# A change to a kernel

A Trainium2 kernel in Tile for eight cores. Each change is traced through the code before it is run; then its result is given, and at the end why.

## The inputs

From the reference program:

~~~python
D_MODEL = 1024
BATCH = 1
SEQ = 256
DEPTH = 2
D_RNN = D_MODEL
N_LRU_BLOCKS = 8
LRU_BLOCK = D_RNN // N_LRU_BLOCKS
CONV_WIDTH = 4
CONV_PAD_LEFT = 1
LRU_C = 8.0
HEAD_DIM = 64
HEADS_PER_GROUP = 4
WINDOWS = (128, 512, 2048)
DILATIONS = (1, 4, 16)
N_GROUPS = len(WINDOWS)
N_ATT_HEADS = N_GROUPS * HEADS_PER_GROUP
ATT_WIDTH = N_ATT_HEADS * HEAD_DIM
ATT_OUT = HEADS_PER_GROUP * HEAD_DIM
ROT_DIM = HEAD_DIM // 4
ROPE_THETA = 500000.0
BAND_BLOCK = 64
N_BRANCHES = 2
IN_WIDTH = 2 * D_RNN + 3 * ATT_WIDTH + N_BRANCHES * D_MODEL
D_FF = 2816
N_EXPERTS = 8
TOP_K = 2
D_EXPERT = 3584
N_DENSE = (DEPTH + 1) // 2
N_MOE = DEPTH // 2
RMS_EPS = 1e-6
kernel_name = "hybrid_rglru_dilated_attn_moe_encoder"
_drawn_inputs = setup_float32
def setup_float32(seed: int = 0) -> dict:
    key = jax.random.key(0)
    ks = jax.random.split(key, 24)
    f32 = jnp.float32
    def nrm(k, shape, fan_in):
        return jax.random.normal(k, shape, f32) * (fan_in ** -0.5)
    u = jax.random.uniform(ks[10], (DEPTH, 2, D_RNN), f32, 0.9, 0.999)
    a0 = u ** (1.0 / LRU_C)
    lru_lambda = jnp.log(a0) - jnp.log1p(-a0)
    return {
        "x": jax.random.normal(ks[0], (BATCH, SEQ, D_MODEL), f32),
        "norm_mix_g": 1.0 + 0.02 * jax.random.normal(ks[1], (DEPTH, D_MODEL), f32),
        "w_in": nrm(ks[2], (DEPTH, D_MODEL, IN_WIDTH), D_MODEL),
        "conv_w": nrm(ks[3], (DEPTH, CONV_WIDTH, D_RNN), CONV_WIDTH),
        "conv_b": 0.02 * jax.random.normal(ks[4], (DEPTH, D_RNN), f32),
        "w_rgate": nrm(ks[5], (DEPTH, 2, N_LRU_BLOCKS, LRU_BLOCK, LRU_BLOCK), LRU_BLOCK),
        "b_rgate": 0.02 * jax.random.normal(ks[6], (DEPTH, 2, D_RNN), f32),
        "w_igate": nrm(ks[7], (DEPTH, 2, N_LRU_BLOCKS, LRU_BLOCK, LRU_BLOCK), LRU_BLOCK),
        "b_igate": 0.02 * jax.random.normal(ks[8], (DEPTH, 2, D_RNN), f32),
        "lru_lambda": lru_lambda,
        "w_proj_lru": nrm(ks[11], (DEPTH, D_RNN, D_MODEL), D_RNN),
        "w_proj_att": nrm(ks[12], (DEPTH, ATT_OUT, D_MODEL), ATT_OUT),
        "w_out": nrm(ks[13], (DEPTH, D_MODEL, D_MODEL), D_MODEL),
        "norm_ffn_g": 1.0 + 0.02 * jax.random.normal(ks[14], (DEPTH, D_MODEL), f32),
        "w_dense_gate": nrm(ks[15], (N_DENSE, D_MODEL, D_FF), D_MODEL),
        "w_dense_up": nrm(ks[16], (N_DENSE, D_MODEL, D_FF), D_MODEL),
        "w_dense_down": nrm(ks[17], (N_DENSE, D_FF, D_MODEL), D_FF),
        "w_router": nrm(ks[18], (N_MOE, D_MODEL, N_EXPERTS), D_MODEL),
        "w_exp_gate": nrm(ks[19], (N_MOE, N_EXPERTS, D_MODEL, D_EXPERT), D_MODEL),
        "w_exp_up": nrm(ks[20], (N_MOE, N_EXPERTS, D_MODEL, D_EXPERT), D_MODEL),
        "w_exp_down": nrm(ks[21], (N_MOE, N_EXPERTS, D_EXPERT, D_MODEL), D_EXPERT),
        "final_norm_g": 1.0 + 0.02 * jax.random.normal(ks[22], (D_MODEL,), f32),
    }
def setup_float32(seed=0):
    import zlib
    import numpy as np
    out = dict(_drawn_inputs(seed))
    spreads = {}
    factors = {'b_rgate': 3.326, 'b_igate': 2.945, 'final_norm_g': 2.824}
    for name, (base, spread) in spreads.items():
        noise = np.random.default_rng([zlib.crc32(name.encode()), seed]).standard_normal(out[name].shape)
        drawn = base * np.exp(spread * noise) if base else spread * noise
        out[name] = __import__('jax').numpy.asarray(drawn.astype(out[name].dtype))
    for name, factor in factors.items():
        out[name] = (out[name] * factor).astype(out[name].dtype)
    return out
def setup_inputs():
    return {k: jnp.asarray(v).astype(jnp.bfloat16) for k, v in setup_float32(0).items()}
~~~

## The kernel

This version passes the check below. Parts that the changes do not touch are left out, as marked.

~~~python
import numpy as np
from concourse import mybir
import concourse.bass as bass
BF = mybir.dt.bfloat16
F32 = mybir.dt.float32
I32 = mybir.dt.int32
U32 = mybir.dt.uint32
ACTF = mybir.ActivationFunctionType
ALU = mybir.AluOpType
AX = mybir.AxisListType
G8 = [list(range(8))]
ALL = ("core_a", "core_b", "hbm")
EPS = 1e-6
WINDOW = 4.0
def input_shard_spec():
    return {
        "conv_w": (None, None, ALL),
        "conv_b": (None, ALL),
        "w_rgate": (None, None, ALL, None, None),
        "b_rgate": (None, None, ALL),
        "w_igate": (None, None, ALL, None, None),
        "b_igate": (None, None, ALL),
# ... lines 23 to 35 left out
    }
def _tables():
    pos = np.arange(256, dtype=np.float32)
    inv = (np.float32(500000.0) ** (-np.arange(0, 16, 2, dtype=np.float32) / np.float32(16))).astype(np.float32)
# ... lines 40 to 64 left out
class Arena:
    def __init__(self, pool, start, size):
        self.pool, self.at, self.end = pool, start, start + size
    def tile(self, shape, dt, name):
        n = int(np.prod(shape[1:])) * (2 if dt == BF else 4)
        n = (n + 31) // 32 * 32
        t = self.pool.tile(list(shape), dt, name=name, offset=self.at)
        self.at += n
        assert self.at <= self.end, (name, self.at, self.end)
        return t
def kernel(tc, ins, outs):
# ... lines 76 to 82 left out
    with (
# ... lines 84 to 87 left out
        tc.psum_pool(name="pst", bufs=1) as PST,
        tc.psum_pool(name="psx", bufs=1) as PX,
    ):
        KB = 1024
        mm = nc.tensor.matmul
        order = tc.manual_schedule(
            engines={mybir.EngineType.PE, mybir.EngineType.Activation, mybir.EngineType.DVE}
        )
        spid = nc.sync.partition_id()
        tpid = nc.tensor.partition_id()
        loads = []
        def load(dst, src):
            i = nc.sync.dma_start(out=dst, in_=src)
            seg = 2 * int(dst.shape[-1])
            cost = 2 * int(np.prod(dst.shape)) / 330e3 * max(1.0, 512 / seg)
            flight = cost
            for j in range(len(loads) - 1, -1, -1):
                flight += loads[j][1]
                if flight > WINDOW:
                    tc.add_manual_dep(
# ... lines 108 to 115 left out
        ident = C.tile([128, 128], BF, name="ident")
        identf = C.tile([128, 128], F32, name="identf")
        tab = C.tile([128, 384], BF, name="tab")
        tri, iota = tab[:, 0:128], tab[:, 128:384]
        ones = C.tile([128, 128], BF, name="ones")
        core = C.tile([128, 98], F32, name="core")
        NROW = 24
        prow = C.tile([NROW, 128], BF, name="prow")
        par = C.tile([128, NROW], F32, name="par")
        pay = C.tile([128, 146], F32, name="pay")
        xnG = C.tile([128, 8, 146], F32, name="xnG")
        R0 = Arena(M, 56 * KB, 56 * KB)
        RD = Arena(M, 112 * KB, 56 * KB)
        RX = Arena(M, 168 * KB, 27 * KB)
        def wset(a, l):
            return dict(
                xy=a.tile([128, 8, 2, 128], BF, f"wxy{l}"),
                gg=a.tile([128, 8, 2, 128], BF, f"wgg{l}"),
                q=a.tile([128, 8, 256], BF, f"wq{l}"),
                q0=a.tile([128, 8, 64], BF, f"wq0{l}"),
                gate=a.tile([128, 4, 128], BF, f"wgate{l}"),
                pl=a.tile([128, 8, 128], BF, f"wpl{l}"),
                pa=a.tile([64, 4, 128], BF, f"wpa{l}"),
                o=a.tile([128, 8, 128], BF, f"wo{l}"),
            )
        W0 = wset(R0, 0)
        fg = R0.tile([128, 8, 352], BF, "fg")
        fu = R0.tile([128, 8, 352], BF, "fu")
        fd = R0.tile([128, 3, 1024], BF, "fd")
        def rset(a1, a2, l):
            return dict(
                rx=a1.tile([128, 2, 8, 64], BF, f"rx{l}"),
                att=a1.tile([64, 8, 128], BF, f"attG{l}"),
                xg=a1.tile([128, 8, 130], F32, f"xgG{l}"),
                lru=a2.tile([128, 8, 256], BF, f"lruG{l}"),
                m=a2.tile([128, 8, 256], BF, f"mG{l}"),
            )
        GR0 = rset(R0, R0, 0)
        xT = [R0.tile([128, 256], F32, "xT0")] + [C.tile([128, 256], F32, name=f"xT{i}") for i in range(1, 4)]
        W1 = wset(RX, 1)
        GR1 = rset(RD, RX, 1)
        frx = RD.tile([128, 8, 256], BF, "frx")
        mask = RD.tile([128, 512], BF, "mask")
        mask0, maskd = mask[:, 0:256], mask[:, 256:512].rearrange("p (g f) -> p g f", g=2)
        convd = RD.tile([128, 8, 128], BF, "convd")
        actbase = RD.at
        x = ins["x"][0]
        xn = [M.tile([128, 1024], BF, name=f"xn{t}", offset=t * 2 * KB) for t in range(2)]
        xs = [M.tile([128, 1024], BF, name=f"xs{t}", offset=(5 + 2 * t) * KB) for t in range(2)]
        prow0 = C.tile([8, 128], BF, name="prow0")
        nc.sync.dma_start(out=ident[:], in_=d_id[:, :])
        for t in range(2):
            load(xn[t][:], x[t * 128 : (t + 1) * 128, :])
        nc.sync.dma_start(out=core[:], in_=d_core[bass.ds(spid, 1), :, :].rearrange("o p f -> (o p) f"))
        nc.scalar.dma_start(out=prow0[:], in_=ins["norm_mix_g"][0].rearrange("(k p) -> k p", p=128))
        wr = C.tile([128, 8], BF, name="wr")
        wrf = C.tile([128, 8], F32, name="wrf")
        gfr = C.tile([1, 256], BF, name="gfr")
        def small_loads():
            sd = nc.sync.dma_start
            sd(out=gfr[:, 128:256], in_=ins["norm_mix_g"][1:2, bass.ds(spid * 128, 128)])
            sd(out=wr[:], in_=ins["w_router"][0])
        def load_w(W, l):
            w = ins["w_in"][l].rearrange("(k p) f -> p k f", p=128)
            H = (slice(0, 4), slice(4, 8))
# ... lines 181 to 219 left out
        ed = ins["w_exp_down"][0, 0].rearrange("(k p) f -> p k f", p=128)
        def load_gu(src, dst):
            for qt in range(8):
                for k in range(8):
                    c = slice(qt * 448, qt * 448 + 448)
                    load(dst[:, k, c], src[:, k, c])
        with order:
            mhalf = C.tile([128, 2], F32, name="mhalf")
            nc.vector.memset(mhalf[:], -0.5)
            warm = C.tile([128, 1], F32, name="warm")
            epst = C.tile([128, 1], F32, name="epst")
            nc.vector.memset(epst[:], 1024 * EPS)
            two = C.tile([128, 1], F32, name="two")
            nc.vector.memset(two[:], 2.0)
            nc.scalar.preload_act_table_set("natural_log_exp_and_others")
            def rsqrt(o, i):
                nc.vector.tensor_scalar(o, i, 1024 * EPS, None, ALU.add)
                nc.gpsimd.tensor_tensor(o, o, mhalf[:, 0 : o.shape[-1]], ALU.pow)
            nc.vector.memset(ones[:], 1.0)
            def keep_warm(n):
                ps = PA.tile([128, 512], F32, name="pa")
                for _ in range(n):
                    mm(ps[:], lhsT=ones[:], rhs=ones[:].unsqueeze(1).to_broadcast([128, 4, 128]), start=True, stop=True)
            keep_warm(4)
            A = Arena(M, actbase, 168 * KB - actbase)
            hT = A.tile([128, 8, 256], BF, "hT")
            act_after_hn = A.at
            rr = C.tile([128, 8], F32, name="rr")
            pp0 = PST.tile([128, 1024], BF, name="tp")
            nc.tensor.transpose(pp0[:, 0:8], prow0[:], ident[0:8, 0:8])
            gm0 = C.tile([128, 8], F32, name="gm0")
            nc.vector.tensor_scalar(gm0[:], pp0[:, 0:8], 32.0, None, ALU.mult)
# ... lines 252 to 254 left out
            for t in range(2):
                pt = PA.tile([128, 512], F32, name="pa")[:].bitcast(BF)
                for k in range(8):
                    nc.tensor.transpose(pt[:, k * 128 : (k + 1) * 128], xn[t][:, k * 128 : (k + 1) * 128], ident[:])
                nc.vector.tensor_tensor(
                    hT[:, 0:6, t * 128 : (t + 1) * 128],
# ... lines 261 to 268 left out
            rsqrt(rr[:, 2:4], rr[:, 0:2])
            def conv_diag(l):
                for j in range(4 * l, 4 * l + 4):
                    nc.gpsimd.tensor_scalar(convd[:, j, :], ident[:], par[:, j : j + 1], None, ALU.mult)
            g32 = C.tile([128, 3], F32, name="g32")
            hb = C.tile([128, 8], F32, name="hb")
            sp = C.tile([128, 3, 4], F32, name="sp")
            sp4 = C.tile([128, 4], F32, name="sp4")
            gfin = C.tile([128, 128], F32, name="gfin")
            def params_a():
                pp = PST.tile([128, 1024], BF, name="tp")
                nc.tensor.transpose(pp[:, 0:NROW], prow[:], ident[0:NROW, 0:NROW])
                nc.vector.tensor_copy(par[:], pp[:, 0:NROW])
                conv_diag(0)
            def params_b():
                nc.vector.tensor_scalar(hb[:], par[:, 10:18], 0.5, None, ALU.mult)
                lam = par[:, 18:22]
                nc.scalar.activation(out=sp[:, 0, :], in_=lam, func=ACTF.Abs)
                nc.scalar.activation(out=sp[:, 1, :], in_=sp[:, 0, :], func=ACTF.Exp, scale=-1.0)
                nc.scalar.activation(out=sp[:, 1, :], in_=sp[:, 1, :], func=ACTF.Ln, bias=1.0)
                nc.scalar.preload_act_table_set("exp_and_others")
                nc.vector.tensor_scalar(sp[:, 2, :], lam, -1.0, 0.0, ALU.mult, ALU.max)
                nc.vector.tensor_tensor(sp[:, 0, :], sp[:, 1, :], sp[:, 2, :], ALU.add)
                nc.vector.tensor_scalar(sp4[:], sp[:, 0, :], 4.0, None, ALU.mult)
            def late_params():
                nc.vector.tensor_scalar(g32[:, 0:2], par[:, 22:24], 32.0, None, ALU.mult)
                nc.vector.tensor_copy(wrf[:], wr[:])
                nc.vector.tensor_copy(identf[:], ident[:])
                pgf = PX.tile([128, 512], F32, name="px")
                mm(pgf[:, 0:128], lhsT=ones[0:1, :], rhs=gfr[:, 0:128], start=True, stop=True)
                mm(pgf[:, 128:129], lhsT=gfr[:, 128:256], rhs=ones[0:1, 0:1], start=True, stop=True)
                nc.vector.tensor_scalar(g32[:, 2:3], pgf[:, 128:129], 32.0, None, ALU.mult)
                nc.vector.tensor_scalar(gfin[:], pgf[:, 0:128], 32.0, None, ALU.mult)
                conv_diag(1)
                po = PST.tile([128, 1024], BF, name="tp")
                for t in range(2):
                    nc.tensor.transpose(po[:, t * 128 : (t + 1) * 128], xn[t][:, bass.ds(tpid * 128, 128)], ident[:])
                nc.scalar.copy(xT[0][:], po[:, 0:256])
            wg = M.tile([128, 8, 3584], BF, name="wg", offset=0)
            load_gu(eg, wg)
            def rows_to_cols_a(rst, A):
                dg = A.tile([128, 2, 2, 128], BF, "dg")
                for t in range(2):
                    nc.vector.tensor_scalar(dg[:, 0, t, :], ident[:], rst[:, t : t + 1], None, ALU.mult)
                for t in range(2):
                    nc.vector.scalar_tensor_tensor(dg[:, 1, t, :], ident[:], rst[:, t : t + 1], dg[:, 0, t, :], ALU.mult, ALU.subtract)
                return dg
            def rows_to_cols_b(dg):
                pr2 = PX.tile([128, 512], F32, name="px")
                for i in range(2):
                    mm(pr2[:, 0:256], lhsT=ones[:], rhs=dg[:, i, :, :].rearrange("p t f -> p (t f)"), start=i == 0, stop=i == 1)
                return pr2
            def rows_to_cols(rst, A):
                pr2 = rows_to_cols_b(rows_to_cols_a(rst, A))
                rb = A.tile([128, 256], F32, "rb")
                nc.scalar.copy(rb[:], pr2[:, 0:256])
                return rb
            def finish_stats(R, A):
                rs = A.tile([128, 4], F32, "rs")
                nc.vector.tensor_reduce(rs[:, 0:2], R["xg"][:, :, 128:130].rearrange("p r s -> p s r"), axis=AX.X, op=ALU.add)
                rsqrt(rs[:, 2:4], rs[:, 0:2])
                return rs[:, 2:4]
            def mixer(l, W, R, cc, sems, hT, xin, xout, gnext):
                A = Arena(M, act_after_hn, 168 * KB - act_after_hn)
                rst = rr[:, 2:4] if l == 0 else finish_stats(R, A)
                rx = R["rx"]
                snd = A.tile([128, 4, 2, 2, 64], BF, "snd")
                pqs = []
                for t in range(2):
                    pq = PA.tile([128, 512], F32, name="pa")
# ... lines 339 to 345 left out
                rb = A.tile([128, 256], F32, "rb")
# ... lines 347 to 351 left out
                for t in range(2):
# ... lines 353 to 355 left out
                    m1 = A.tile([128, 4, 16], F32, f"m1{t}")
                    m2 = A.tile([128, 4, 2, 8], F32, f"m2{t}")
# ... lines 358 to 370 left out
                px = PA.tile([128, 512], F32, name="pa")
                for k in range(8):
                    mm(px[:, 0:256], lhsT=W["xy"][:, k, 0, :], rhs=hT[:, k, :], start=k == 0, stop=k == 7)
                py = PA.tile([128, 512], F32, name="pa")
                def y_part(ks):
                    for k in ks:
                        mm(py[:, 0:256], lhsT=W["xy"][:, k, 1, :], rhs=hT[:, k, :], start=k == 0, stop=k == 7)
                if l == 1:
                    y_part(range(8))
                p0 = PA.tile([128, 512], F32, name="pa")
                for k in range(8):
                    mm(p0[:, 0:64], lhsT=hT[:, k, bass.ds((tpid % 2) * 128, 128)], rhs=W["q0"][:, k, :], start=k == 0, stop=k == 7)
                ro = A.tile([128, 2], F32, "ro")
# ... lines 384 to 386 left out
                xp = A.tile([128, 264], BF, "xp")
                nc.gpsimd.memset(xp[:, 0:1], 0.0)
                nc.gpsimd.memset(xp[:, 257:264], 0.0)
                nc.vector.tensor_tensor(xp[:, 1:257], px[:, 0:256], rb[:], ALU.mult)
                ge3 = A.tile([128, 256], F32, "ge3")
                if l == 0:
# ... lines 393 to 395 left out
                q0 = A.tile([128, 64], BF, "q0")
                q0s = A.tile([128, 64], F32, "q0s")
                nc.scalar.activation(out=q0s[:], in_=p0[:, 0:64], func=ACTF.Copy, scale=ro[:, 1:2])
                r1 = A.tile([128, 16], F32, "r1")
                r2 = A.tile([128, 2, 8], F32, "r2")
# ... lines 401 to 405 left out
                pc = PA.tile([128, 512], F32, name="pa")
# ... lines 407 to 410 left out
                xc = A.tile([128, 256], BF, "xc")
                xcf = A.tile([128, 256], F32, "xcf")
                nc.scalar.activation(out=xc[:], in_=pc[:, 0:256], func=ACTF.Identity, bias=par[:, 8 + l : 9 + l])
                nc.vector.tensor_scalar(xcf[:], pc[:, 0:256], par[:, 8 + l : 9 + l], None, ALU.add)
                pg = PSS.tile([128, 1024], F32, name="ps")
                for j in range(4):
                    mm(pg[:, j * 256 : (j + 1) * 256], lhsT=W["gate"][:, j, :], rhs=xc[:], start=True, stop=True)
                if l == 0:
                    y_part(range(4, 8))
                tg_at = A.at
                tg = A.tile([128, 4, 256], F32, "tgate")
# ... lines 422 to 426 left out
                ge = A.tile([128, 3, 256], F32, "ge")
# ... lines 428 to 430 left out
                la = A.tile([128, 2, 256], F32, "la")
# ... lines 432 to 436 left out
                av = A.tile([128, 2, 256], F32, "av")
                th = A.tile([128, 2, 256], F32, "th")
                e2 = A.tile([128, 2, 256], F32, "e2")
# ... lines 440 to 444 left out
                pt = PST.tile([128, 1024], BF, name="tp")
                qk = A.tile([128, 6, 128], BF, "qk")
                nc.tensor.transpose(pt[:, 0:128], rx[:, 0, 0:2, :].rearrange("p a d -> p (a d)"), ident[:])
                for t in range(2):
                    nc.tensor.transpose(pt[:, (2 + t) * 128 : (3 + t) * 128], rx[:, t, 3:5, :].rearrange("p a d -> p (a d)"), ident[:])
                    nc.tensor.transpose(pt[0:64, (4 + t) * 128 : (5 + t) * 128], rx[:, t, 2, :], ident[:])
                nc.tensor.transpose(pt[0:64, 128:256], q0[:], ident[:])
                ix = A.tile([128, 2, 256], F32, "ix")
                nc.vector.scalar_tensor_tensor(
# ... lines 454 to 459 left out
                S = PSS.tile([128, 1024], F32, name="ps")
                Sv = S[:, 0:768].rearrange("p (g f) -> p g f", g=3)
                mm(S[:, 0:256], lhsT=ident[:], rhs=mask0, start=True, stop=False, skip_group_check=True)
                mm(S[:, 256:512], lhsT=ident[:], rhs=maskd[:, 0:1, :].to_broadcast([128, 2, 128]), start=False, stop=False, skip_group_check=True)
                mm(S[:, 512:768], lhsT=ident[:], rhs=maskd[:, 1:2, :].to_broadcast([128, 2, 128]), start=True, stop=False)
                mm(Sv[:, 1, :], lhsT=qk[0:64, 0, :], rhs=qk[0:64, 2:4, :].rearrange("p a b -> p (a b)"), start=False, stop=False, skip_group_check=True)
                mm(Sv[:, 2, :], lhsT=qk[64:128, 0, :], rhs=qk[64:128, 2:4, :].rearrange("p a b -> p (a b)"), start=False, stop=True)
                mm(Sv[:, 0, :], lhsT=qk[0:64, 1, :], rhs=qk[0:64, 4:6, :].rearrange("p a b -> p (a b)"), start=False, stop=True, skip_group_check=True)
                tp1 = e2
                nc.vector.scalar_tensor_tensor(tp1[:], e2[:], 1.0, th[:], ALU.add, ALU.mult)
                sm = A.tile([128, 4], F32, "sm")
                nc.vector.tensor_reduce(sm[:, 0:1], S[:, 0:768], axis=AX.X, op=ALU.max, negate=True)
                nc.vector.scalar_tensor_tensor(ge[:, 2, :], ge[:, 1, :], 1.0, ge3[:], ALU.add, ALU.mult)
                P = A.tile([128, 3, 256], BF, "P")
                def root(d):
                    nc.scalar.activation(out=tp1[:, d, :], in_=tp1[:, d, :], func=ACTF.Ln, scale=0.25)
                    nc.scalar.activation(out=tp1[:, d, :], in_=tp1[:, d, :], func=ACTF.Exp, scale=0.5)
                root(0)
                nc.scalar.activation(out=P[:], in_=Sv, func=ACTF.Exp, bias=sm[:, 0:1], accum_out=sm[:, 1:2])
                root(1)
                pgg = PA.tile([128, 512], F32, name="pa")
                for j in range(2):
                    for k in range(8):
                        mm(pgg[:, j * 256 : (j + 1) * 256], lhsT=W["gg"][:, k, j, :], rhs=hT[:, k, :], start=k == 0, stop=k == 7)
                hh = A.tile([128, 2, 256], F32, "hh")
                nc.vector.tensor_tensor(ix[:, 0, :], ix[:, 0, :], tp1[:, 0, :], ALU.mult)
                nc.vector.tensor_tensor_scan(hh[:, 0, :], av[:, 0, :], ix[:, 0, :], 0.0, ALU.mult, ALU.add)
                nc.vector.reciprocal(sm[:, 2:3], sm[:, 1:2])
                dgs = A.tile([128, 128], BF, "dgs")
                nc.vector.tensor_scalar(dgs[:], ident[:], sm[:, 2:3], None, ALU.mult)
                nc.vector.tensor_tensor(ix[:, 1, :], ix[:, 1, :], tp1[:, 1, :], ALU.mult)
                keep_warm(4)
                pt2 = PSS.tile([128, 1024], F32, name="ps")
                for i in range(6):
                    mm(pt2[:, i * 128 : (i + 1) * 128], lhsT=P[:, i // 2, (i % 2) * 128 : (i % 2 + 1) * 128], rhs=dgs[:], start=True, stop=True)
                PT = A.tile([128, 6, 128], BF, "PT")
                nc.scalar.copy(PT[:, 0:4, :].rearrange("p a b -> p (a b)"), pt2[:, 0:512])
                nc.scalar.copy(PT[:, 4:6, :].rearrange("p a b -> p (a b)"), pt2[:, 512:768])
                nc.vector.tensor_tensor_scan(hh[:, 1, ::-1], av[:, 1, ::-1], ix[:, 1, ::-1], 0.0, ALU.mult, ALU.add)
                pat = PA.tile([128, 512], F32, name="pa")
                for i in range(6):
                    mm(pat[0:64, 0:128], lhsT=rx[:, i % 2, 5 + i // 2, :], rhs=PT[:, i, :], start=i == 0, stop=i == 5)
                attb = A.tile([64, 128], BF, "attb")
                nc.scalar.copy(attb[:], pat[0:64, 0:128])
                nc.scalar.preload_act_table_set("exp_and_others")
                nc.vector.tensor_tensor(hh[:, 0, :], hh[:, 0, :], hh[:, 1, :], ALU.add)
                lru = A.tile([128, 256], BF, "lru")
                nc.vector.scalar_tensor_tensor(lru[:], hh[:, 0, :], 0.5, ge[:, 2, :], ALU.mult, ALU.mult)
# ... lines 508 to 511 left out
                if l == 0:
                    late_params()
                keep_warm(10)
                B = Arena(M, tg_at, 8 * KB)
                tb = B.tile([128, 2, 256], F32, "tb")
# ... lines 517 to 520 left out
                xg0 = B.tile([128, 256], F32, "xg0")
                nc.gpsimd.tensor_scalar(xg0[:], xin[:], g32[:, gnext : gnext + 1], None, ALU.mult)
                gh = B.tile([128, 1], F32, "gh")
                nc.gpsimd.tensor_scalar(gh[:], g32[:, gnext : gnext + 1], 0.5, None, ALU.mult)
                pb = PA.tile([128, 512], F32, name="pa")
                for h in range(4):
                    mm(pb[:, 256:512], lhsT=W["pa"][:, h, :], rhs=R["att"][:, 2 * h : 2 * h + 2, :].rearrange("p a b -> p (a b)"), start=h == 0, stop=h == 3)
                pb2 = PA.tile([128, 512], F32, name="pa")
                for k in range(8):
                    mm(pb2[:, 0:256], lhsT=W["pl"][:, k, :], rhs=R["lru"][:, k, :], start=k == 0, stop=k == 7)
                mg = B.tile([128, 2, 256], F32, "mg")
                nc.vector.scalar_tensor_tensor(mg[:, 1, :], tb[:, 1, :], 1.0, pb[:, 256:512], ALU.add, ALU.mult)
                nc.vector.scalar_tensor_tensor(mg[:, 0, :], tb[:, 0, :], 1.0, pb2[:, 0:256], ALU.add, ALU.mult)
                mb = B.tile([128, 256], BF, "mb")
                nc.vector.tensor_tensor(mb[:], mg[:, 0, :], mg[:, 1, :], ALU.add)
                cc.remote_dma_broadcast_einops(R["m"][:], mb[:], remote_sem=sems[3], repeat="R p f -> S p R f")
                cc.wait_inc(sems[3], 16, acquire=[R["m"][:]])
                keep_warm(10)
                pw = PA.tile([128, 512], F32, name="pa")
                for k in range(8):
                    mm(pw[:, 0:256], lhsT=W["o"][:, k, :], rhs=R["m"][:, k, :], start=k == 0, stop=k == 7)
                if l == 0:
                    xg = B.tile([128, 130], F32, "xg")
                    nc.vector.scalar_tensor_tensor(xout[:], pw[:, 0:256], 0.5, xin[:], ALU.mult, ALU.add)
                    nc.vector.scalar_tensor_tensor(xg[:, 0:128].bitcast(BF), pw[:, 0:256], gh[:, 0:1], xg0[:], ALU.mult, ALU.add)
                else:
                    xg = B.tile([128, 256], F32, "xg")
# ... lines 548 to 550 left out
            def gather(xg, xsl, R, cc, sa):
                A = Arena(M, act_after_hn, 168 * KB - act_after_hn)
                sq = A.tile([128, 256], BF, "sq")
                nc.scalar.activation(out=sq[:], in_=xsl[:], func=ACTF.Square)
                pr = PA.tile([128, 512], F32, name="pa")
                for t in range(2):
                    mm(pr[:, t : t + 1], lhsT=sq[:, t * 128 : (t + 1) * 128], rhs=ones[:, 0:1], start=True, stop=True)
                nc.scalar.copy(xg[:, 128:130], pr[:, 0:2])
                cc.remote_dma_broadcast_einops(R["xg"][:], xg[:], remote_sem=sa, repeat="R p f -> S p R f")
                keep_warm(7)
                cc.wait_inc(sa, 16, acquire=[R["xg"][:]])
            shared = [GR0[k][:] for k in GR0] + [GR1[k][:] for k in GR1] + [frx[:], xnG[:]]
            with tc.collective(replica_groups=G8, shared_outs=shared, sems=12) as cc:
# ... lines 564 to 566 left out
                A = Arena(M, act_after_hn + 4 * KB, 164 * KB - act_after_hn)
                hN = GR0["xg"][:].bitcast(BF)[:, :, 0:256]
                fh = A.tile([128, 3, 256], BF, "fh")
                pfs = []
                rb = None
                for m in range(3):
                    n = 128 if m < 2 else 96
                    pf = PA.tile([128, 512], F32, name="pa")
# ... lines 575 to 579 left out
                    zz = A.tile([128, 256], F32, f"fz{m}")
                    tt = A.tile([128, 256], F32, f"ft{m}")
# ... lines 582 to 585 left out
                xg0 = A.tile([128, 256], F32, "fxg0")
                nc.gpsimd.tensor_scalar(xg0[:], xT[1][:], g32[:, 2:3], None, ALU.mult)
                gh = A.tile([128, 1], F32, "fgh")
                nc.gpsimd.tensor_scalar(gh[:], g32[:, 2:3], 0.5, None, ALU.mult)
                fs = A.tile([128, 8, 256], BF, "fsnd")
                pdv = [PX.tile([128, 512], F32, name="px")[:]] + [PA.tile([128, 512], F32, name="pa")[:] for _ in range(3)]
                for ms in ((0, 1), (2,)):
                    for j in range(4):
                        pd = pdv[j]
                        for jj in range(2):
                            for m in ms:
                                n = 128 if m < 2 else 96
                                mm(
# ... lines 599 to 602 left out
                                    stop=m == 2,
                                    skip_group_check=True,
                                )
                        if ms[0]:
# ... lines 607 to 612 left out
                cc.wait_inc(sm[5], 16, acquire=[frx[:]])
                keep_warm(10)
                pd = PA.tile([128, 512], F32, name="pa")
                for k in range(8):
                    mm(pd[:, 0:256], lhsT=ident[:], rhs=frx[:, k, :], start=k == 0, stop=k == 7)
                fy = A.tile([128, 256], F32, "fy")
                nc.vector.tensor_tensor(fy[:], pd[:, 0:256], rb[:], ALU.mult)
                xg = A.tile([128, 130], F32, "fxg")
                nc.vector.scalar_tensor_tensor(xT[2][:], fy[:], 0.5, xT[1][:], ALU.mult, ALU.add)
                nc.vector.scalar_tensor_tensor(xg[:, 0:128].bitcast(BF), fy[:], gh[:, 0:1], xg0[:], ALU.mult, ALU.add)
                wu = M.tile([128, 8, 3584], BF, name="wu", offset=56 * KB)
# ... lines 624 to 626 left out
                A = Arena(M, act_after_hn, 168 * KB - act_after_hn)
                xb = A.tile([128, 256], BF, "xb3")
                nc.scalar.copy(xb[:], xg[:])
                sq = A.tile([128, 256], BF, "sq2")
                nc.scalar.activation(out=sq[:], in_=xT[3][:], func=ACTF.Square)
                pt = PST.tile([128, 1024], BF, name="tp")
                pl = PA.tile([128, 512], F32, name="pa")
                for t in range(2):
                    ts = slice(t * 128, (t + 1) * 128)
                    mm(pl[:, t * 9 : t * 9 + 8], lhsT=xg[:, ts], rhs=wrf[:], start=True, stop=True)
                for t in range(2):
                    ts = slice(t * 128, (t + 1) * 128)
                    nc.tensor.transpose(pt[:, ts], xb[:, ts], ident[:])
                for t in range(2):
                    ts = slice(t * 128, (t + 1) * 128)
                    mm(pl[:, t * 9 + 8 : t * 9 + 9], lhsT=sq[:, ts], rhs=ones[:, 0:1], start=True, stop=True)
                nc.scalar.copy(pay[:, 0:128].bitcast(BF), pt[:, 0:256])
                nc.vector.tensor_copy(pay[:, 128:146], pl[:, 0:18])
                cc.remote_dma_broadcast_einops(xnG[:], pay[:], remote_sem=sm[11], repeat="R p f -> S p R f")
                cc.wait_inc(sm[11], 16, acquire=[xnG[:]])
            wd = M.tile([128, 28, 1024], BF, name="wd", offset=112 * KB)
# ... lines 648 to 653 left out
            L = Arena(M, 168 * KB, 27 * KB)
            heT = L.tile([128, 28, 256], BF, "heT")
            XeT = L.tile([128, 8, 256], BF, "XeT")
            x3n = L.tile([128, 2, 128], F32, "x3n")
            Sc = L.tile([128, 2, 256], BF, "Sc")
            tE = [L.tile([128, 256], F32, f"tE{i}") for i in range(2)]
            yT = L.tile([128, 8, 256], BF, "yT")
# ... lines 661 to 664 left out
            oh = L2.tile([128, 2, 256], BF, "oh")
            ohw = L.tile([128, 2, 256], BF, "ohw")
            pes = [PA.tile([128, 2, 256], F32, name="pa") for i in range(4)]
            for i in range(4):
                mm(pes[i][:].rearrange("p a b -> p (a b)"), lhsT=ident[:], rhs=yT[:, 0:2, :].rearrange("p a b -> p (a b)"), start=True, stop=True)
            for i in range(3):
                for _ in range(1):
                    mm(pes[i][:].rearrange("p a b -> p (a b)"), lhsT=ident[:], rhs=yT[:, 0:2, :].rearrange("p a b -> p (a b)"), start=True, stop=True)
            rt = C.tile([128, 64], F32, name="rt")
            ssum = C.tile([128, 2, 9], F32, name="ssum")
            v8 = C.tile([128, 2, 8], F32, name="v8")
            i8 = C.tile([128, 2, 8], U32, name="i8")
            nc.vector.tensor_reduce(
                ssum[:].rearrange("p a b -> p (a b)"), xnG[:, :, 128:146].rearrange("p r s -> p s r"), axis=AX.X, op=ALU.add
            )
            rstd = rt[:, 0:2]
            rsqrt(rstd, ssum[:, :, 8])
            xv = xnG[:].bitcast(BF)
            for t in range(2):
                nc.vector.max(v8[:, t, :], ssum[:, t, 0:8])
                nc.vector.max_index(i8[:, t, :], v8[:, t, :], ssum[:, t, 0:8])
            eq = rt[:, 4:8]
            eqv = eq.rearrange("p (t i) -> p t i", t=2)
            nc.vector.tensor_scalar(eqv, i8[:, :, 0:2], core[:, 96:97], None, ALU.is_equal)
            sel = C.tile([128, 2], BF, name="sel")
            nc.vector.tensor_tensor(sel[:], eqv[:, :, 0], eqv[:, :, 1], ALU.add)
            nc.vector.tensor_scalar(rt[:, 8:10], sel[:], -512.0, 512.0, ALU.mult, ALU.add)
            nc.vector.tensor_tensor(rt[:, 12:14], v8[:, :, 1], v8[:, :, 0], ALU.subtract)
            nc.vector.tensor_tensor(rt[:, 12:14], rt[:, 12:14], rstd, ALU.mult)
            nc.scalar.activation(out=rt[:, 14:16], in_=rt[:, 12:14], func=ACTF.Exp)
            nc.scalar.preload_act_table_set("silu_and_others")
            ppc = PSS.tile([128, 1024], F32, name="ps")
            ppos = ppc[:, 0:512]
            pcnt = ppc[:, 512:1024]
            mm(ppos[:, 0:2], lhsT=tri, rhs=sel[:], start=True, stop=False, skip_group_check=True)
            mm(ppos[:, 1:2], lhsT=ones[:], rhs=sel[:, 0:1], start=False, stop=True, skip_group_check=True)
            mm(pcnt[0:1, 0:1], lhsT=ones[:, 0:1], rhs=sel[:, 0:1], start=True, stop=False)
            mm(pcnt[0:1, 0:1], lhsT=ones[:, 0:1], rhs=sel[:, 1:2], start=False, stop=True)
            cnt = C.tile([1, 1], I32, name="cnt")
            nc.vector.tensor_scalar(cnt[:], pcnt[0:1, 0:1], 1.0, None, ALU.max)
            nc.vector.tensor_tensor(rt[:, 10:12], rt[:, 8:10], ppos[:, 0:2], ALU.add)
            for t in range(2):
                nc.vector.tensor_scalar(oh[:, t, :], iota, rt[:, 10 + t : 11 + t], rt[:, t : t + 1], ALU.is_equal, ALU.mult)
            sh = {}
            for nm, eng in (("pe", nc.tensor), ("act", nc.scalar), ("dve", nc.vector)):
                n = eng.value_load(cnt[0:1, 0:1], min_val=1, max_val=256)
                r1 = eng.shape_register(0)
                eng.move_shape([r1], [[(1, n)]])
                sh[nm] = r1
                if nm == "act" or nm == "dve":
                    r2 = eng.shape_register(1)
                    eng.move_shape([r2], [[(1, n), (256, 2)]])
                    sh[nm + "2"] = r2
            def dyn(ap, r):
                return ap.shape_from_register(sh[r])
            for j in range(4):
                px = pes[j]
                for jj in range(2):
                    for t in range(2):
                        mm(dyn(px[:, jj, :], "pe"), lhsT=xv[:, 2 * j + jj, t * 128 : (t + 1) * 128], rhs=dyn(oh[:, t, :], "pe"), start=t == 0, stop=t == 1)
                if j % 2:
                    nc.scalar.activation(out=dyn(XeT[:, 2 * j : 2 * j + 2, :], "act2"), in_=dyn(px[:], "act2"), func=ACTF.Copy)
                else:
                    nc.vector.tensor_copy(dyn(XeT[:, 2 * j : 2 * j + 2, :], "dve2"), dyn(px[:], "dve2"))
            nc.vector.tensor_scalar(rt[:, 16:18], rt[:, 14:16], 1.0, None, ALU.add)
            nc.vector.reciprocal(rt[:, 18:20], rt[:, 16:18])
            nc.vector.tensor_tensor(rt[:, 20:22], rt[:, 14:16], eqv[:, :, 1], ALU.mult)
            nc.vector.tensor_tensor(rt[:, 20:22], rt[:, 20:22], eqv[:, :, 0], ALU.add)
            nc.vector.tensor_tensor(rt[:, 22:24], rt[:, 20:22], rt[:, 18:20], ALU.mult)
            for t in range(2):
                nc.vector.tensor_scalar(ohw[:, t, :], iota, rt[:, 10 + t : 11 + t], rt[:, 22 + t : 23 + t], ALU.is_equal, ALU.mult)
            for m in range(28):
                pe = pes[m % 4]
                for j, w in enumerate((wg, wu)):
                    for k in range(8):
                        mm(dyn(pe[:, j, :], "pe"), lhsT=w[:, k, m * 128 : (m + 1) * 128], rhs=dyn(XeT[:, k, :], "pe"), start=k == 0, stop=k == 7)
                te = tE[m % 2]
                nc.scalar.activation(out=dyn(te[:], "act"), in_=dyn(pe[:, 0, :], "act"), func=ACTF.Silu)
                nc.vector.tensor_tensor(heT[:, m, :], te[:], pe[:, 1, :], ALU.mult)
            pt = PST.tile([128, 1024], BF, name="tp")
            for hf in range(2):
                for t in range(2):
                    nc.tensor.transpose(
                        pt[:, (hf * 2 + t) * 128 : (hf * 2 + t + 1) * 128], ohw[:, t, hf * 128 : (hf + 1) * 128], ident[:]
                    )
            nc.scalar.copy(Sc[:].rearrange("p a b -> p (a b)"), pt[:, 0:512])
            pn = PSS.tile([128, 1024], F32, name="ps")
            for t in range(2):
                nc.tensor.transpose(pn[:, t * 128 : (t + 1) * 128], xT[3][:, t * 128 : (t + 1) * 128], identf[:])
            nc.vector.tensor_copy(x3n[:].rearrange("p a b -> p (a b)"), pn[:, 0:256])
            nc.scalar.preload_act_table_set("sqrt_and_others")
            TL = Arena(M, 0, 56 * KB)
            yn = TL.tile([128, 2, 1024], BF, "yn")
            osnd = [TL.tile([128, 8, 128], BF, f"osnd{t}") for t in range(2)]
            orx = [TL.tile([128, 8, 128], BF, f"orx{t}") for t in range(2)]
            fpay = [TL.tile([128, 66], F32, f"fpay{t}") for t in range(2)]
            fG = [TL.tile([128, 8, 66], F32, f"fG{t}") for t in range(2)]
            fin = [TL.tile([128, 1024], BF, f"fin{t}") for t in range(2)]
            x4 = [TL.tile([128, 128], F32, f"x4{t}") for t in range(2)]
            scr = [TL.tile([128, 128], F32, f"scr{t}") for t in range(2)]
            fs2 = [TL.tile([128, 4], F32, f"fs2{t}") for t in range(2)]
            with tc.collective(replica_groups=G8, shared_outs=[o[:] for o in orx + fG], sems=4) as cc:
                sm = cc.sems
                def down(c, k0, k1):
                    for k in range(k0, k1):
                        mm(
                            dyn(pes[c // 2][:, c % 2, :], "pe"),
                            lhsT=wd[:, k, c * 128 : (c + 1) * 128],
                            rhs=dyn(heT[:, k, :], "pe"),
                            start=k == 0 and c % 2 == 0,
                            stop=k == 27,
                            skip_group_check=True,
                        )
                def scatter(j):
                    po = PA.tile([128, 512], F32, name="pa")
                    pts = [po[:, 0:256], po[:, 256:512] if j < 3 else PX.tile([128, 512], F32, name="px")[:, 0:256]]
                    for t in range(2):
                        for hf in range(2):
                            mm(pts[t], lhsT=Sc[:, hf, t * 128 : (t + 1) * 128], rhs=yn[:, hf, j * 256 : (j + 1) * 256], start=hf == 0, stop=hf == 1)
                    for t in range(2):
                        dst = osnd[t][:, 2 * j : 2 * j + 2, :].rearrange("p a b -> p (a b)")
                        if t == 0:
                            nc.scalar.copy(dst, pts[t])
                        else:
                            nc.vector.tensor_copy(dst, pts[t])
                def unturn(j):
                    if j % 2:
                        pt = PSS.tile([128, 1024], F32, name="ps")[:].bitcast(BF)[:, 0:512]
                    else:
                        pt = PST.tile([128, 1024], BF, name="tp")[:, 0:512]
                    for hf in range(2):
                        for jj in range(2):
                            nc.tensor.transpose(
                                pt[:, hf * 256 + jj * 128 : hf * 256 + (jj + 1) * 128], yT[:, 2 * j + jj, hf * 128 : (hf + 1) * 128], ident[:]
                            )
                    nc.vector.tensor_copy(yn[:, :, j * 256 : (j + 1) * 256], pt.rearrange("p (h f) -> p h f", h=2))
                for k0, k1 in ((0, 10), (10, 18), (18, 22)):
                    for c in range(8):
                        down(c, k0, k1)
                for j in range(4):
                    if j > 1:
                        scatter(j - 2)
                    for k0, k1 in ((22, 25), (25, 28)):
                        for c in (2 * j, 2 * j + 1):
                            down(c, k0, k1)
                    nc.scalar.activation(out=dyn(yT[:, 2 * j : 2 * j + 2, :], "act2"), in_=dyn(pes[j][:], "act2"), func=ACTF.Copy)
                    if j:
                        unturn(j - 1)
                unturn(3)
                scatter(2)
                scatter(3)
                for t in range(2):
                    cc.remote_dma_broadcast_einops(orx[t][:], osnd[t][:], remote_sem=sm[t], rearrange="R p S c -> S p R c")
                for t in range(2):
                    cc.wait_inc(sm[t], 16, acquire=[orx[t][:]])
                    pf = PA.tile([128, 512], F32, name="pa")
                    for k in range(8):
                        mm(pf[:, 0:128], lhsT=ident[:], rhs=orx[t][:, k, :], start=k == 0, stop=k == 7)
                    nc.vector.tensor_tensor(x4[t][:], pf[:, 0:128], x3n[:, t, :], ALU.add)
                    nc.vector.tensor_tensor(fpay[t][:, 0:64].bitcast(BF), x4[t][:], gfin[:], ALU.mult)
                    nc.scalar.activation(out=scr[t][:], in_=x4[t][:], func=ACTF.Square, accum_out=fpay[t][:, 64:65])
                    nc.vector.memset(fpay[t][:, 65:66], 0.0)
                    cc.remote_dma_broadcast_einops(fG[t][:], fpay[t][:], remote_sem=sm[2 + t], repeat="R p f -> S p R f")
                for t in range(2):
                    cc.wait_inc(sm[2 + t], 16, acquire=[fG[t][:]])
                    nc.vector.tensor_reduce(fs2[t][:, 0:1], fG[t][:, :, 64], axis=AX.X, op=ALU.add)
                    nc.scalar.activation(out=fs2[t][:, 2:3], in_=fs2[t][:, 0:1], func=ACTF.Sqrt, bias=epst[:, 0:1])
                    nc.vector.reciprocal(fs2[t][:, 1:2], fs2[t][:, 2:3])
                for t in range(2):
                    nc.vector.tensor_scalar(
                        fin[t][:].rearrange("p (r c) -> p r c", r=8), fG[t][:].bitcast(BF)[:, :, 0:128], fs2[t][:, 1:2], None, ALU.mult
                    )
                    nc.sync.dma_start(out=out[0, t * 128 : (t + 1) * 128, :], in_=fin[t][:])
~~~

## The check

Each version is built for the chip and then run in the instruction-level simulator with its race detector on. The run must end, and the outputs must be finite and agree with the reference within bounds. A version can fail by a data race, a semaphore race, a deadlock, NaN or inf, wrong values, a read of memory that it has not written, or a refusal by the build. The simulator fills memory that was never written with NaN and refuses most reads of bytes that still belong to an earlier tile. Tile gives a tile its slot at its first write; tiles of one tag take their slots in the order in which the code first writes them, while other ready work may be reordered; a deadlock over slots is found when the kernel is built.

## Change 1, to the kernel above

~~~diff
--- before.py
+++ after.py
@@ -488,7 +488,6 @@
                 dgs = A.tile([128, 128], BF, "dgs")
                 nc.vector.tensor_scalar(dgs[:], ident[:], sm[:, 2:3], None, ALU.mult)
                 nc.vector.tensor_tensor(ix[:, 1, :], ix[:, 1, :], tp1[:, 1, :], ALU.mult)
-                keep_warm(4)
                 pt2 = PSS.tile([128, 1024], F32, name="ps")
                 for i in range(6):
                     mm(pt2[:, i * 128 : (i + 1) * 128], lhsT=P[:, i // 2, (i % 2) * 128 : (i % 2 + 1) * 128], rhs=dgs[:], start=True, stop=True)
@@ -700,8 +699,8 @@
             mm(ppos[:, 1:2], lhsT=ones[:], rhs=sel[:, 0:1], start=False, stop=True, skip_group_check=True)
             mm(pcnt[0:1, 0:1], lhsT=ones[:, 0:1], rhs=sel[:, 0:1], start=True, stop=False)
             mm(pcnt[0:1, 0:1], lhsT=ones[:, 0:1], rhs=sel[:, 1:2], start=False, stop=True)
-            cnt = C.tile([1, 1], I32, name="cnt")
-            nc.vector.tensor_scalar(cnt[:], pcnt[0:1, 0:1], 1.0, None, ALU.max)
+            cnt = C.tile([1, 2], I32, name="cnt")
+            nc.vector.tensor_scalar(cnt[:, 0:1], pcnt[0:1, 0:1], 1.0, None, ALU.max)
             nc.vector.tensor_tensor(rt[:, 10:12], rt[:, 8:10], ppos[:, 0:2], ALU.add)
             for t in range(2):
                 nc.vector.tensor_scalar(oh[:, t, :], iota, rt[:, 10 + t : 11 + t], rt[:, t : t + 1], ALU.is_equal, ALU.mult)
@@ -726,6 +725,8 @@
                     nc.scalar.activation(out=dyn(XeT[:, 2 * j : 2 * j + 2, :], "act2"), in_=dyn(px[:], "act2"), func=ACTF.Copy)
                 else:
                     nc.vector.tensor_copy(dyn(XeT[:, 2 * j : 2 * j + 2, :], "dve2"), dyn(px[:], "dve2"))
+            nc.vector.tensor_scalar(rt[0:1, 24:25], pcnt[0:1, 0:1], -12.0, 912.0, ALU.mult, ALU.add)
+            nc.vector.tensor_scalar(cnt[:, 1:2], rt[0:1, 24:25], 1.0, 512.0, ALU.max, ALU.min)
             nc.vector.tensor_scalar(rt[:, 16:18], rt[:, 14:16], 1.0, None, ALU.add)
             nc.vector.reciprocal(rt[:, 18:20], rt[:, 16:18])
             nc.vector.tensor_tensor(rt[:, 20:22], rt[:, 14:16], eqv[:, :, 1], ALU.mult)
@@ -787,6 +788,19 @@
                             nc.scalar.copy(dst, pts[t])
                         else:
                             nc.vector.tensor_copy(dst, pts[t])
+                nf = nc.tensor.value_load(cnt[0:1, 1:2], min_val=1, max_val=512)
+                rf = nc.tensor.shape_register(1)
+                nc.tensor.move_shape([rf], [[(1, nf)]])
+                wps = PX.tile([128, 512], F32, name="px")
+                def filler(n):
+                    for _ in range(n):
+                        mm(
+                            wps[:].shape_from_register(rf),
+                            lhsT=ident[:],
+                            rhs=XeT[:, 0:2, :].rearrange("p a b -> p (a b)").shape_from_register(rf),
+                            start=True,
+                            stop=True,
+                        )
                 def unturn(j):
                     if j % 2:
                         pt = PSS.tile([128, 1024], F32, name="ps")[:].bitcast(BF)[:, 0:512]
@@ -798,21 +812,25 @@
                                 pt[:, hf * 256 + jj * 128 : hf * 256 + (jj + 1) * 128], yT[:, 2 * j + jj, hf * 128 : (hf + 1) * 128], ident[:]
                             )
                     nc.vector.tensor_copy(yn[:, :, j * 256 : (j + 1) * 256], pt.rearrange("p (h f) -> p h f", h=2))
-                for k0, k1 in ((0, 10), (10, 18), (18, 22)):
+                for k0, k1 in ((0, 6), (6, 10), (10, 13), (13, 16), (16, 18), (18, 20), (20, 22)):
                     for c in range(8):
                         down(c, k0, k1)
+                    filler(3)
                 for j in range(4):
-                    if j > 1:
-                        scatter(j - 2)
                     for k0, k1 in ((22, 25), (25, 28)):
                         for c in (2 * j, 2 * j + 1):
                             down(c, k0, k1)
                     nc.scalar.activation(out=dyn(yT[:, 2 * j : 2 * j + 2, :], "act2"), in_=dyn(pes[j][:], "act2"), func=ACTF.Copy)
+                    if j < 3:
+                        filler(1)
                     if j:
                         unturn(j - 1)
+                    if j > 1:
+                        scatter(j - 2)
                 unturn(3)
                 scatter(2)
                 scatter(3)
+                keep_warm(4)
                 for t in range(2):
                     cc.remote_dma_broadcast_einops(orx[t][:], osnd[t][:], remote_sem=sm[t], rearrange="R p S c -> S p R c")
                 for t in range(2):
@@ -830,7 +848,6 @@
                     nc.vector.tensor_reduce(fs2[t][:, 0:1], fG[t][:, :, 64], axis=AX.X, op=ALU.add)
                     nc.scalar.activation(out=fs2[t][:, 2:3], in_=fs2[t][:, 0:1], func=ACTF.Sqrt, bias=epst[:, 0:1])
                     nc.vector.reciprocal(fs2[t][:, 1:2], fs2[t][:, 2:3])
-                for t in range(2):
                     nc.vector.tensor_scalar(
                         fin[t][:].rearrange("p (r c) -> p r c", r=8), fG[t][:].bitcast(BF)[:, :, 0:128], fs2[t][:, 1:2], None, ALU.mult
                     )
~~~

### Trace

1. The diff, in order.
 - Mixer: `keep_warm(4)` before `pt2` goes; tag "pa", PE only.
 - `cnt` grows from [1, 1] to [1, 2] I32; the first write goes to `cnt[:, 0:1]`.
 - Two vector instructions write `rt[0:1, 24:25]` from `pcnt`, then `cnt[:, 1:2]`.
 - The tail adds `nf`, PE shape register 1, `wps` (tag "px") and `filler`, which multiplies `ident` by the first nf flat elements of `XeT[:, 0:2, :]`.
 - The down chunks become (0,6), (6,10), (10,13), (13,16), (16,18), (18,20), (20,22), each followed by `filler(3)`.
 - In the j loop `scatter(j - 2)` moves behind `unturn(j - 1)`; `filler(1)` follows j = 0, 1, 2.
 - `keep_warm(4)` is added after `scatter(3)`.
 - The last two t loops are merged.

2. Removed `keep_warm(4)`. Its tile is local, written by its own matmuls and never read. Does `pt2` need it? `pt2` takes `P` and `dgs`, written by `activation(out=P[:]...)` and `tensor_scalar(dgs[:]...)`. Nothing waits on the removed tile, so only the rotation of "pa" slots shifts.

3. `cnt`. The three loads still read `cnt[0:1, 0:1]`, written under the same name. Each tile gets at least a 32-byte slot in SBUF, so the extra 4 bytes are harmless. The second column is written by Vector before PE reads it with `value_load(cnt[0:1, 1:2]...)`, and Tile draws that dependency.

4. The new arithmetic. Is `pcnt` still alive? It is the second half of `ppc`, tag "ps", and the next "ps" tile is `pn`, created after the 28 expert steps, so its first write comes behind this read. `pcnt[0:1, 0:1]` was filled by two matmuls with start then stop. One PSUM input and an SBUF output are legal for Vector. `rt` is 64 wide and the printed uses stop at column 24 exclusive, so column 24 is free. The value is max(1, min(512, 912 - 12n)), with n this core's token count: n = 76 gives 1, n = 70 gives 72, n = 64 gives 144, n = 50 gives 312, n = 34 or less gives 512. All lie inside min_val=1 and max_val=512.

5. PE shape register. `sh["pe"]` uses register 0 on the tensor engine; `rf` uses 1. Registers 1 of scalar and vector belong to other engines. No overwrite of `sh["pe"]` is printed, so the later `down` still uses n.

6. `wps`. The output is at most 512 fp32, which is one 2 KiB bank, the limit the Trainium skill gives for a matmul. Every filler uses start=True and nothing reads it. The next "px" tile is in `scatter(3)`, behind the last filler at j = 2 in the PE order. With a single slot that order still releases it: no cycle.

7. Who writes what the filler reads? The operand is `XeT[:, 0:2, :].rearrange("p a b -> p (a b)")` cut to nf elements, so columns 0 to nf - 1 of k = 0, then k = 1 beyond 256. The printed writers are `activation(out=dyn(XeT[:, 2 * j : 2 * j + 2, :], "act2")...)` and `tensor_copy(dyn(XeT[:, 2 * j : 2 * j + 2, :], "dve2")...)`. Both take their shape from `[(1, n), (256, 2)]`: columns 0 to n - 1 of each k. For k = 0, 1 that is the j = 0 copy.

 With n = 64, columns 0..63 of k = 0 are written and nf = 144 reads 0..143: 80 columns have no printed writer. With n = 50 the read goes over all of k = 0 and 56 columns of k = 1, of which 206 and 6 have none. The read stays within written columns only when 912 - 12n <= n, so n >= 71.

8. Can every core have n >= 71? TOP_K = 2 over 256 tokens makes 512 choices across eight cores, a mean of 64. At least one core has n <= 64 and so nf >= 144. The overrun is therefore certain for some core, whatever the router draws.

9. What lies in those bytes? L starts at 168 KB; `heT` takes 14 KB, so `XeT` is at 182..186 KB. `W1` starts at 168 KB too: xy 4, gg 4, q 4, q0 1, gate 1 put `pl` at 182..184, `pa` at 184..185 and `o` at 185..187. The first 1 KB that the filler may read lies over layer 1's `pl` weights. Columns past n thus still hold an earlier tile's data unless something fills `XeT` whole.

10. Is there such a fill? None is printed. Lines 661 to 664 are left out, between `yT` and `oh`; they must define `L2` and give `yT` its first write, since the warm matmuls read `yT[:, 0:2, :]`. `tE` also needs a fill there or nearby, because `tensor_tensor(heT[:, m, :], te[:], pe[:, 1, :], ALU.mult)` reads 256 columns. `XeT` had no such need: its only former reader is `rhs=dyn(XeT[:, k, :], "pe")`, exactly n columns. Whether a hidden line covers it cannot be seen; the printed lines leave the read open.

11. Down chunks. The ranges join at 6, 10, 13, 16, 18, 20, 22, then 25 and 28: each k once. For bank `pes[0]`, c = 0 at k = 0 carries start; c = 1 then finds clear bits and overwrites its own columns, as the Trainium skill's PSUM page describes. Fillers sit in another bank, so their bit clears do not touch these sums.

12. The j loop. At j = 2 the PE order is down 4, 5, filler, `unturn(1)`, `scatter(0)`. `scatter(0)` reads `yn` from `unturn(0)` at j = 1. Its "pa" slot can come from `pes[0]`, last read by the copy at j = 0. At j = 3, `scatter(1)` follows `unturn(2)` and needs only `unturn(1)`. All order backwards in the code, so no cycle appears.

13. `keep_warm(4)` after `scatter(3)` takes one "pa" tile, whose predecessor is a scatter tile already read by copies that do not wait on PE's later work. It releases after its own matmuls, before `pf`. This closes.

14. Merged loop. For t = 0, `fin[0]` reads `fG[0]` and `fs2[0][:, 1:2]`, both ready after `wait_inc(sm[2])`. The wait on `sm[3]` for t = 1 depends on broadcasts issued in the preceding loop, which is unchanged. Nothing here can stall.

15. Weighing. The arithmetic, banks, slots and semaphores close. The one fault is the filler's operand in step 7: it is certain on at least one core by step 8 if `XeT` has no full fill, and the bytes belonged to `pl`. Its result is discarded, so values would not differ, but the check refuses the read itself. The forecast is a read of unwritten or earlier-tile bytes, met at the first `filler(3)`; the doubt is the four hidden lines.

Verdict before the run: it reads memory that it has not written, or goes out of bounds (chance of passing: 39 in 100).

### Result

The version read memory that it had not written, or went out of bounds.

~~~text
concourse.bass_interp.WorkerFailure: Worker process crashed during simulation: 1 (exit code 1), 2 (exit code 1), 4 (exit code 1), 5 (exit code 1), 6 (exit code 1), 7 (exit code 1)
Worker 1 raised RuntimeError: Attempt to read data for sbuf tensor XeT_1249 (id: 168) accessed memory that's potentially conflicting with
- wpl1_152 (line 71, id: 40)
(The other workers' errors are in this exception's `raised`, and on stderr.)
~~~

## Trying a fix

Steps 7 to 9 found this: `XeT_1249` is the filler's operand `XeT[:, 0:2, :]`, and `wpl1_152` is layer 1's `pl` beneath it, met on workers 1, 2, 4, 5, 6 and 7. The filler needs 512 adjacent written columns; `wd[:, 0, 0:512]` has them without extra writes.

~~~diff
--- before.py
+++ after.py
@@ -798,5 +798,5 @@
                             wps[:].shape_from_register(rf),
                             lhsT=ident[:],
-                            rhs=XeT[:, 0:2, :].rearrange("p a b -> p (a b)").shape_from_register(rf),
+                            rhs=wd[:, 0, 0:512].shape_from_register(rf),
                             start=True,
                             stop=True,
~~~

The first eight `down` calls read all 1024 columns of `wd[:, 0, :]` on 128 partitions before any filler, so its first 512 are written, and `wd` at 112 KB stays clear of `TL`. Shape, count and output remain the same and no space is added. The crash came before the tail ended, so a fault in the moved `scatter` calls or the merged loop could still show; their order looks sound. Chance of passing: 88 in 100.

The patched version passed the check.

The run confirms that `wd[:, 0, 0:512]` is written before each filler reads it and that the tail ends without a race or a deadlock, the patched version not having been run on a chip. The patch cures the fault and gives up nothing of the change: the length, the count and the output tile stay. Another row that `down` has already read, such as `wd[:, 1, 0:512]`, would also do. The moved `scatter` calls and the merged loop were not tested alone. The message prints the error of worker 1 only, so the opening of this section says too much where it has the same overlap met on all six workers.

## Why change 1 failed

The rule is the check's, as the section on it states: a version can fail by a read of memory never written, and most reads of bytes still owned by an earlier tile are refused. Before the change every reader of `XeT` was `rhs=dyn(XeT[:, k, :], "pe")`, whose length n is also the length of the writers.

On a chip the stale values would reach only `wps`, which nothing reads, so by the code only the checker objects.

The trace in hindsight. Steps 7 to 9 decided it. One number in step 4 is false: n = 34 gives 912 - 408 = 504, and only n = 33 or less gives 512; the verdict does not turn on it. Step 10 left lines 661 to 664 open; the result settles that nothing there covers the columns read. Step 8's "at least one core" was a lower bound; six workers failed. Which error the other five raised is not printed, likely the same one. The patched version passed with only the operand changed, which bears out the findings of steps 11 to 14 that the rest closes.

To carry over. When an instruction reads a tile with its own runtime length, even a filler whose result is discarded, compare that length with the length the tile's writers used, at several counts, and find which earlier tile owned the remaining bytes.
